# A change to a kernel

A Trainium2 kernel in raw Bass. Each change is traced through the code before it is run; then its result is given, and at the end why.

## The inputs

From the reference program:

~~~python
D_MODEL = 1024
BATCH = 1
SEQ = 1024
DEPTH = 2
CHUNK = 64
N_META = 16
Q_BLOCK = 128
HEAD_DIM = 64
DIFF_WIDTH = D_MODEL // 2
FOX_WIDTH = D_MODEL - DIFF_WIDTH
DIFF_HEADS = DIFF_WIDTH // (2 * HEAD_DIM)
FOX_HEADS = FOX_WIDTH // HEAD_DIM
ROT_DIM = HEAD_DIM // 4
ROPE_THETA = 500000.0
RMS_EPS = 1e-6
SUBLN_EPS = 1e-5
COL_SIZES = (DIFF_WIDTH, DIFF_WIDTH, DIFF_WIDTH, DIFF_WIDTH,
             FOX_WIDTH, FOX_WIDTH, FOX_WIDTH, FOX_HEADS, FOX_WIDTH)
D_IN = 4 * DIFF_WIDTH + 4 * FOX_WIDTH + FOX_HEADS
DEPTH_2 = 1
CTX_LEN = 256
GRID_W = 64
RET_W = D_MODEL // 2
RET_HEADS = 4
RET_HEAD_DIM = RET_W // RET_HEADS
FOURIER_W = D_MODEL - RET_W
FOURIER_GROUPS = 4
FOURIER_GROUP_DIM = FOURIER_W // FOURIER_GROUPS
MIX_W = RET_W + FOURIER_W
IN_W = 4 * RET_W + FOURIER_W
D_FF = ((8 * D_MODEL // 3 + 127) // 128) * 128
CONV_WIDTH = 3
CHUNK_2 = 128
ROPE_BASE = 10000.0
NORM_EPS = 1e-6
N_MOD = 6
_drawn_inputs = setup_inputs
def setup_inputs(seed=0):
    out = dict(first_inputs(seed))
    for name, value in second_inputs(seed + 1).items():
        if name != "x":
            out[name + "_2"] = value
    return out
def setup_inputs(seed=0):
    import zlib
    import numpy as np
    out = dict(_drawn_inputs(seed))
    spreads = {}
    factors = {'forget_bias': 3.333, 'subln_gain': 5.236, 'conv_b_2': 5.707}
    for name, (base, spread) in spreads.items():
        noise = np.random.default_rng([zlib.crc32(name.encode()), seed]).standard_normal(out[name].shape)
        drawn = base * np.exp(spread * noise) if base else spread * noise
        out[name] = __import__('jax').numpy.asarray(drawn.astype(out[name].dtype))
    for name, factor in factors.items():
        out[name] = (out[name] * factor).astype(out[name].dtype)
    return out
~~~

## The kernel

This version passes the check below. Parts that the changes do not touch are left out, as marked.

~~~python
from contextlib import ExitStack
import numpy as np
import concourse.bass as bass
from concourse import mybir
F32 = mybir.dt.float32
F32R = mybir.dt.float32r
ALU = mybir.AluOpType
ACT = mybir.ActivationFunctionType
AX = mybir.AxisListType
SEQ = 1024
NM = 16
L = SEQ + NM
# ... lines 13 to 16 left out
LAM_INIT = [0.8 - 0.6 * float(np.exp(-0.3 * l)) for l in range(2)]
# ... lines 18 to 46 left out
    def take(self, key, freed_by, among, but=None):
        return self.hold(key, freed_by, min((b for b in among if b != but), key=lambda b: self.taken[b]))
    def hold(self, key, freed_by, b):
        before, self.freed[b] = self.freed[b], freed_by
# ... lines 51 to 62 left out
def build(nc, A, S, O):
    ctx = ExitStack()
    with ctx:
# ... lines 66 to 76 left out
        AH = sb("AH", [128, KT, L], F32R)
        AL = sb("AL", [128, KT, L], F32R)
# ... lines 79 to 83 left out
        SM = sb("SM", [128, 64])[:, :]
        COLS = sb("COLS", [128, 96])[:, :]
        with ExitStack() as first_block:
# ... lines 87 to 96 left out
            GT, OTt, TMP, FIN = (own(n, [128, L])[:, :] for n in ("GT", "OTt", "TMP", "FIN"))
# ... lines 98 to 104 left out
        HT = top[:, 0:8192].rearrange("p (a b) -> p a b", a=8)
# ... lines 106 to 109 left out
        HM = OTt[:, 0:1024]
        JK = TMP[:, 0:1024]
# ... lines 112 to 114 left out
        RSTD = SM[:, 8:26]
# ... lines 116 to 120 left out
        hs, os_, xs, ada, adap = S["hs"], S["os"], S["xs"], S["ada"], S["adap"]
# ... lines 122 to 152 left out
        LAT = [[Vf[:, 0:1024], Vf[:, 1024:2048]], [TMP[:, 0:1024], FIN[:, 0:1024]]]
# ... lines 154 to 189 left out
        PLAN, WI = [], {}
        def weight(key, src, split=True):
            WI[key] = len(PLAN)
            PLAN.append((src, split))
        def ada_weight(i):
            c, kk = i // 2, i % 2
            weight(("ada", i), A["w_ada_2"][0][512 * kk:512 * kk + 512, 256 * c:256 * c + 256].rearrange("(k p) n -> p k n", p=128), False)
# ... lines 197 to 237 left out
        SPLITS = [w for w, (_, split) in enumerate(PLAN) if split]
        TURN = {w: i for i, w in enumerate(SPLITS)}
        NEXT = {w: n for w, n in zip(SPLITS, SPLITS[1:])}
        def slot32(w):
            return w % 2
        def split_slot(w):
            return TURN[w] % 2
        BLOCKS = [[(6, 7), (4, 5), (2, 3), (0, 1), (8,)], [(6, 7), (4, 5), (2, 3), (0, 1)]]
        def width(j):
            return NM if j == 8 else NM + 128 * (j + 1)
        def region(j, m):
            if j == 7:
                return 1520 * m
            return 1536 * m + (240 if j == 3 else 0)
        def region_banks(j, m):
            a = region(j, m)
            return range(a // 512, (a + width(j) - 1) // 512 + 1)
        def parts(l, g, bi):
            blk = BLOCKS[l][bi]
            tiles = [8] if blk == (8,) else [8] + list(range(blk[1] + 1))
            return [tiles[0:1]] + [tiles[i:i + 2] for i in range(1, len(tiles), 2)]
        def maps(g):
            return range(2) if g >= 4 else range(1)
        TMP_FREED, P_SLOT, P_FREED, ST_SLOT, ST_FREED, PT_SLOT, PT_FREED, PT_SIDE, T2_SLOT = ({} for _ in range(9))
        def projections(l, g, kind):
            steps = [("split", NEXT[WI[l, g, kind]])]
            for ci in range(3):
                steps += chunk(g, kind, ci)
                if ci == 0 and (l, g, kind) in ADA_OF:
                    steps.append(("late", 1, ("ada", ADA_OF[l, g, kind])))
            if kind == "v":
                steps += [("late", 2 + 2 * quad, ("turn_v", g, quad)) for quad in range(3)]
            if kind == "f":
                steps += [("late", 2 + 5 * i, ("forget", i)) for i in range(4)]
            return steps
        def chunk(g, kind, ci):
            steps = [("unit", g, kind, ci, k) for k in range(KT)]
            if kind in "qk" and g < 4:
# ... lines 276 to 283 stand in the diff
            groups = [[] for _ in range(8)]
            now = [-1]
            def put(share, *step):
                if step[0] == "scores" and step[2] == 7:
                    now[0] += 1
                groups[now[0]].append((step, share))
            def w(j):
                return width(j) / 1040.0
            def js(g, bi):
                return [(g, j) for j in reversed(blocks[bi])]
            for gj in js(0, 0):
                put(6, "scores", *gj)
                put(3, "exp", *gj)
                put(3, "norm", *gj)
            for i, (g, bi) in enumerate(seq):
                new = js(*seq[i + 1]) if i + 1 < len(seq) else []
                if new:
                    put(1 + 2 * w(new[0][1]), "scores", *new[0])
                turns = [(m, n) for m in maps(g) for n in range(len(parts(l, g, bi)))]
                first_exp = 1 if g < 4 else len(parts(l, g, bi)) - 1
                for k, (m, n) in enumerate(turns):
                    put(3 if k == len(turns) - 1 else 1.5, "tr", g, bi, m, n)
                    if k == min(first_exp, len(turns) - 1) and new:
                        put(1, "exp", *new[0])
                if len(new) > 1:
                    put(1 + 3 * w(new[1][1]), "scores", *new[1])
                put(2, "av", g, bi)
                if new:
                    put(1, "norm", *new[0])
                if len(new) > 1:
                    put(2 * w(new[1][1]), "exp", *new[1])
                if bi == len(blocks) - 1:
                    if g < 4:
# ... lines 317 to 322 left out
        def attention_order(l):
            windows = [first_projections(l)] + [[st for g, kind in window for st in projections(l, g, kind)] for window in SLICES[1:]]
# ... lines 325 to 333 left out
            def unit(w):
                while w:
# ... lines 336 to 340 left out
                    if st[0] == "unit":
# ... lines 342 to 348 left out
            while unit(windows[0]):
                pass
            for g in range(8):
                w = windows[g + 1]
                total = sum(s for _, s in groups[g]) * (0.8 if g == 7 else 1.0)
                n_units = sum(1 for st in w if st[0] == "unit")
                given, shares, reloaded = 0, 0.0, 0
                for step, share in groups[g]:
                    if step[0] == "scores" and step[1] < 4 and ("rope_end", step[1], "k", 2) not in done:
                        flush(("rope_end", step[1], "k", 2))
                    if step[0] == "av" and ("turn_v", step[1], 2) not in done:
                        while w and w[0][0] == "unit" and w[0][2] == "v":
                            given += unit(w)
                        flush(("turn_v", step[1], 2))
                    if step == ("gate", 7):
                        while unit(w):
# ... lines 365 to 367 left out
                    while given < min(n_units, n_units * shares / total):
                        given += unit(w)
                    if g == 7 and not w and step[0] in ("tr", "av", "norm") and reloaded < 7:
                        steps.append(("reload", reloaded))
                        reloaded += 1
                while unit(w):
# ... lines 374 to 378 left out
        for l in range(2):
# ... lines 380 to 383 left out
            for st in STEPS[l]:
# ... lines 385 to 390 left out
                elif st[0] == "exp":
# ... lines 392 to 397 left out
                elif st[0] == "tr":
# ... lines 399 to 413 left out
                elif st[0] == "unit" and st[4] == 7:
# ... lines 415 to 418 left out
                elif st[0] == "rope":
# ... lines 420 to 429 left out
        squared, root, logged, rstd = count("squared"), count("root"), count("logged"), count("rstd")
        scaled, fill_tr, fill_hi, fill_lo, fill_tb = count("scaled"), count("fill_tr"), count("fill_hi"), count("fill_lo"), count("fill_tb")
        lat_hi = count("lat_hi")
        gemm_mm, proj_out = count("gemm_mm"), count("proj_out")
        ff, ff_exp = count("ff"), count("ff_exp")
        rope_mm, rope_sin, rope_cos, roped, qk_hi, qk_lo = (count("rope_mm"), count("rope_sin"), count("rope_cos"), count("roped"),
                                                            count("qk_hi"), count("qk_lo"))
# ... lines 437 to 476 left out
        def tr(e, out, in_):
# ... lines 478 to 481 left out
        def tensor_fill(e, tag, tiles, freed_by):
            for gi in range(0, len(tiles), 4):
                for k in range(KT):
# ... lines 485 to 488 left out
                    for i, x in enumerate(tiles[gi:gi + 4]):
# ... lines 490 to 492 left out
                        m = tr(e, bank(b)[:, o:o + r], x[:, 128 * k:128 * k + 128])
                        o += r
                    m.then_inc(*fill_tr.mark((tag, gi, k)))
        def tensor_norm_fill(e, l, p, among=range(8)):
            tiles = LAT[p % 2] if l == "lat" else [FFN_TILES[t] for t in PAIRS[p]] if l == "ffn" else [SCALED[l][t] for t in PAIRS[p]]
            for t in PAIRS[p]:
                e.wait_ge(*scaled.at((l, t)))
            for k in range(KT):
# ... lines 501 to 503 left out
                for i, x in enumerate(tiles):
                    r = x.shape[0]
                    m = tr(e, bank(b)[:, 128 * i:128 * i + r], x[:, 128 * k:128 * k + 128])
# ... lines 507 to 520 left out
        def tensor_attention(e, l):
# ... lines 522 to 527 left out
            def step_unit(g, kind, ci, k):
# ... lines 529 to 549 left out
            def step_fill(p):
                tensor_norm_fill(e, l, p)
            def step_ada(i):
                w = WI["ada", i]
                s = slot32(w)
                b = turn_bank(("ada", i), (ada_copied, i))
# ... lines 556 to 561 left out
            def step_rope(g, kind, ci):
# ... lines 563 to 566 left out
                b = turn_bank(("rope",) + key, (rope_sin, key))
                e.wait_ge(*proj_out.at(key))
                mm(e, bank(b)[:, 0:n], rotm, TMP[:, c:c + n], True, True).then_inc(*rope_mm.mark(key))
            def step_turn_v(g, quad):
# ... lines 571 to 573 left out
                for i, t in enumerate(range(4 * quad, min(4 * quad + 4, 9))):
                    cc, n = (NM + 128 * t, 128) if t < 8 else (0, NM)
                    m = tr(e, bank(b)[0:n, 128 * i:128 * i + 128], TMP[:, cc:cc + n])
# ... lines 577 to 629 left out
            def step_tr(g, bi, m, n):
# ... lines 631 to 638 left out
                for i, t in enumerate(part):
                    for jj, j in enumerate(blk):
# ... lines 641 to 644 left out
                        x = tr(e, bank(b)[0:kr, 256 * i + 128 * jj:256 * i + 128 * jj + rows], P[0:rows, P_SLOT[l, g, j, m], ka:ka + kr])
# ... lines 646 to 666 left out
            def step_fin2(g):
                for ci, (c, n) in enumerate(FIN_CH[l]):
                    b = turn_bank(("fin", l, g, ci), (fin_ms, (l, g, ci)))
                    e.wait_ge(*fin_sq.at((l, g)))
                    mm(e, bank(b)[:, 0:n], ones, FIN[:, c:c + n], True, True).then_inc(*fin_mm.mark((l, g, ci)))
            do = {"unit": step_unit, "fill": step_fill, "ada": step_ada, "rope": step_rope, "turn_v": step_turn_v, "scores": step_scores, "tr": step_tr,
                  "av": step_av, "fin2": step_fin2}
            for st in STEPS[l]:
                if st[0] in do:
                    do[st[0]](*st[1:])
# ... lines 677 to 750 left out
        def tensor_mixer(e):
# ... lines 752 to 756 left out
            def turn(h, what, half, after, src):
# ... lines 758 to 761 left out
                for i in range(4):
                    m = tr(e, bank(b)[:, 128 * i:128 * i + 128], src(i))
# ... lines 764 to 935 left out
        N_TILES = [HT[:, t, :] for t in range(8)] + [HM[0:NM, :]]
        FIN_CH = [CH, [(NM, 352), (NM + 352, 336), (NM + 688, 336)]]
        OUT_COLS = [[NM + 128 * t for t in range(8)] + [0], [NM + 128 * t for t in range(8)]]
        PAIRS = [(0, 1), (2, 3), (4, 5), (6, 7), (8,)]
        PAIR_ORDER = [4, 0, 1, 2, 3]
        PAIR_AT = [(2 * 128 * p + NM, 256) for p in range(4)] + [(0, NM)]
        SCALED = [N_TILES, [Vf[:, 0:1024], Vf[:, 1024:2048], GT[:, 0:1024], FIN[:, 0:1024]] * 2 + [N_TILES[8]]]
# ... lines 943 to 958 left out
        def scalar(e):
            done = [0]
            def split_to(w):
                while done[0] < len(SPLITS) and SPLITS[done[0]] <= w:
                    v = SPLITS[done[0]]
                    s, t = slot32(v), split_slot(v)
                    if done[0] >= 2:
                        c, k = W_OVER.get(SPLITS[done[0] - 2], (w_lo, v))
                        e.wait_ge(*c.at(k))
                    e.wait_ge(*w_in[s].at(v))
                    e.activation(WH[:, t, :], W32[:, s, :], ACT.Copy).then_inc(*w_hi.mark(v))
                    done[0] += 1
            def statistics(tag, tiles, ready, cols, junk):
                r = 128
                for i, x in enumerate(tiles):
                    r = x.shape[0]
                    for c, k in ready(i):
                        e.wait_ge(*c.at(k))
                    if squared.n:
                        e.wait_ge(squared.sem, squared.n)
                    e.activation(junk[0:r, :], x, ACT.Square, accum_out=cols[0:r, i:i + 1]).then_inc(*squared.mark((tag, i)))
                e.wait_ge(*squared.at((tag, len(tiles) - 1)))
                e.activation(cols[0:r, :], cols[0:r, :], ACT.Sqrt, scale=1.0 / D, bias=EPS[0:r, :]).then_inc(*root.mark(tag))
            def fill(tag, tiles, gain, bias=None, tb=None):
                at_, n = 0, 0
                for gi in range(0, len(tiles), 4):
                    tot = sum(rows for rows, _ in tiles[gi:gi + 4])
                    c = tiles[gi][1]
                    for k in range(KT):
                        b = banks.place.get((tag, gi, k), 0)
                        e.wait_ge(*fill_tr.at((tag, gi, k)))
                        if bias is None:
                            e.activation(AH[:, k, c:c + tot], bank(b)[:, 0:tot], ACT.Copy, scale=gain(k)).then_inc(*fill_hi.mark((tag, gi, k)))
                        else:
                            if n >= 2:
                                e.wait_ge(*fill_lo.at((tag, gi, k - 2) if k >= 2 else (tag, gi - 4, k + 6)))
                            e.activation(tb[:, n % 2, 0:tot], bank(b)[:, 0:tot], ACT.Identity, scale=gain(k), bias=bias(k)).then_inc(
                                *fill_tb.mark((tag, gi, k)))
                            n += 1
            def norm_stats(l, p):
                def ready(i):
# ... lines 1000 to 1006 stand in the diff
                    b = banks.place.get((l, p, k), 0)
# ... lines 1008 to 1013 stand in the diff
                        split_to(WI[l, 0, "k"])
                    if 1 <= i < 4:
                        norm_fill(l, PAIR_ORDER[i - 1])
            def attention(l):
                def qk_free(g, kind):
                    if g >= 2:
                        for m in range(2):
                            e.wait_ge(*score_mm[m].at((l, g - 2, BLOCKS[l][-1][0])))
                def step_split(w):
                    split_to(w)
                def step_fill(p):
                    norm_fill(l, p)
                def step_set_up():
                    e.wait_ge(*const_in[1].at("all"))
                    e.activation(eyer[:, :, :].rearrange("p a b -> p (a b)"), MASKF[:, 0:256], ACT.Copy)
                    e.activation(maskr[:, :, :].rearrange("p a b -> p (a b)"), MASKF[:, 256:640], ACT.Copy)
                    e.activation(selr[:, :, :].rearrange("p a b -> p (a b)"), SELF, ACT.Copy).then_inc(*const_split.mark(0))
                    e.wait_ge(*cs_in.at(0))
                    e.activation(CT, CS, ACT.Exp, scale=-1.0).then_inc(*lam_a.mark("cs"))
                    for i in range(2):
                        e.wait_ge(*lam_v.at((i, 1)))
                        e.activation(SM[:, 4:6], SM[:, 2:4], ACT.Exp).then_inc(*lam_a.mark(i))
                def step_forget(i):
                    if i == 0:
                        e.wait_ge(*ff.at((l, 1)))
                        e.activation(AF, AF, ACT.Exp, scale=-1.0).then_inc(*ff_exp.mark((l, 0)))
                    elif i == 1:
                        e.wait_ge(*ff.at((l, 4)))
                        e.activation(UF, UF, ACT.Ln).then_inc(*ff_exp.mark((l, 1)))
                    elif i == 2:
                        e.wait_ge(*ff.at((l, "sum")))
                        e.activation(C2[0:8, :], AF, ACT.Copy)
                        e.activation(C2[64:72, :], AF, ACT.Copy).then_inc(*ff_exp.mark((l, 2)))
                def step_unit(g, kind, ci, k):
# ... lines 1048 to 1074 left out
                def step_rope_end(g, kind, ci):
# ... lines 1076 to 1081 left out
                def step_exp(g, j):
# ... lines 1083 to 1090 left out
                            e.wait_ge(*NAMED[what].at(k))
                        e.activation(P[0:rows, P_SLOT[u], 0:W], PSf[0:rows, o:o + W], ACT.Exp, bias=st[:, 0:1], accum_out=st[:, 1:2]).then_inc(
                            *exped.mark(u))
                def step_tr(g, bi, m, n):
                    key = (l, g, bi, m, n)
                    if PT_SIDE[key] != "act":
                        return
                    b = banks.place.get(("pt",) + key, 0)
                    e.wait_ge(*pt_mm.at(key))
                    if PT_FREED[l, g, bi, m]:
                        what, k = PT_FREED[l, g, bi, m]
                        e.wait_ge(*NAMED[what].at(k))
                    o, i = pt_evac(l, g, bi, parts(l, g, bi)[n], PT_SLOT[l, g, bi, m], b)
                    e.activation(o, i, ACT.Copy).then_inc(*pt_act.mark(key))
                def step_fin1(g):
                    a = FIN_CH[l][0][0]
                    if g:
                        e.wait_ge(*fin.at((l, g - 1)))
                    e.wait_ge(*av_out.at((l, g, len(BLOCKS[l]) - 1)))
                    e.activation(FIN[:, a:L], OTt[:, a:L], ACT.Square).then_inc(*fin_sq.mark((l, g)))
                def step_fin2(g):
                    a = FIN_CH[l][0][0]
                    e.wait_ge(*fin_ms.at((l, g, 2)))
                    e.activation(FIN[:, a:L], FIN[:, a:L], ACT.Ln).then_inc(*fin_log.mark((l, g, 0)))
                    e.wait_ge(*fin_log.at((l, g, 0)))
                    e.activation(FIN[:, a:L], FIN[:, a:L], ACT.Exp, scale=-0.5).then_inc(*fin_log.mark((l, g, 1)))
                def step_reload(g):
                    c, n = (0, L) if l == 0 else (NM, SEQ)
                    if g == 0:
                        e.wait_ge(*gemm_mm.at((l, 7, "g", 2)))
                    if g < 7:
                        e.wait_ge(*o_in[g % 2].at((l, g)))
                    else:
# ... lines 1124 to 1130 stand in the diff
                        do[st[0]](*st[1:])
            def out_splits(name):
                for q in range(4):
                    if name == ("out", 1) and q == 1:
                        ctx_stats()
                        gates()
                    if name == ("out", 1) and q == 2:
                        e.wait_ge(*mod.at(2))
                        fill("ctx", [(128, 0), (128, 128)], lambda k: G1[:, 1, k:k + 1], lambda k: B1[:, 1, k:k + 1], TBc)
                    for kk in range(2):
                        split_to(WI[name, q, kk] + ((q, kk) < (3, 1)))
                    if name == ("out", 1) and q == 2:
                        decays()
            def ctx_stats():
                e.wait_ge(*o_lo.at((1, 7)))
                statistics("ctx", XC, lambda t: [(xc_in[t], 0)], RSTD[:, 16:18], JK2)
            def gates():
                e.wait_ge(*lg_v.at(1))
                e.activation(K2[:, 8:16], K2[:, 8:16], ACT.Exp, scale=-1.0).then_inc(*lam_a.mark(("lg", 0)))
                e.wait_ge(*lg_v.at(4))
                e.activation(K2[:, 16:24], K2[:, 16:24], ACT.Ln).then_inc(*lam_a.mark(("lg", 1)))
            def decays():
                e.wait_ge(*dec_in.at(0))
                e.wait_ge(*lg_v.at("end"))
                for dr in range(2):
                    for h in range(4):
                        lg = LG[:, 4 * dr + h:4 * dr + h + 1]
                        e.activation(ZE[:, 4 * dr + h, :], DEC[:, 4 * dr:4 * dr + 4], ACT.Exp, scale=lg).then_inc(*dec_exp.mark(("ze", dr, h)))
                        e.activation(XI[:, h, dr, :], DEC[:, 8 + 128 * dr:136 + 128 * dr], ACT.Exp, scale=lg).then_inc(*dec_exp.mark(("xi", dr, h)))
                for h in range(4):
                    if h:
                        e.wait_ge(*dm_v.at(h - 1))
                    e.activation(E1, DEC[:, 264:392], ACT.Exp, scale=LG[:, h:h + 1]).then_inc(*dm_exp.mark((h, 0)))
                    e.activation(E2, DEC[:, 392:520], ACT.Exp, scale=LG[:, 4 + h:5 + h]).then_inc(*dm_exp.mark((h, 1)))
            def final_stats(p):
                statistics(("fin", p), [HT[:, t, :] for t in PAIRS[p]], lambda i: [(out_added, (("out", 1), 3, p))], RSTD[:, 2 * p:2 * p + 2], JK2)
            def lat_stats(p):
                statistics(("lat", p), [HT[:, t, :] for t in PAIRS[p]], lambda i: [(fg_mul, PAIRS[p][i])], RSTD[:, 8 + 2 * p:10 + 2 * p], JK2)
# ... lines 1169 to 1176 left out
            def between_blocks():
# ... lines 1178 to 1181 left out
                for q in range(4):
                    split_to(WI["ctx", q, 1])
# ... lines 1184 to 1186 left out
                    split_to(WI["ctx", q, 1] + 1)
# ... lines 1188 to 1191 left out
            def mixer():
                turns = [None, None]
                def project(h, kind, ci):
                    c, n = CH2[ci]
                    if (ci == 0 and (h or kind not in "qk")) or (ci == 1 and h == 0 and kind == "k"):
                        split_to(WI["mix", h, kind] + 1)
# ... lines 1198 to 1209 left out
                split_to(WI["mix", 0, "k"])
# ... lines 1211 to 1215 left out
                for h in range(4):
# ... lines 1217 to 1221 left out
                    else:
                        split_to(WI["fou", 0] + 1)
# ... lines 1224 to 1242 left out
            def fourier():
# ... lines 1244 to 1250 left out
                for g in range(4):
                    split_to(WI["fou", g] + 1)
# ... lines 1253 to 1261 left out
                    if g == 3:
                        split_to(WI["dft", 1])
# ... lines 1264 to 1271 left out
                split_to(WI["out2", 0, 0])
                for i in range(5):
# ... lines 1274 to 1276 left out
                    if i == 3:
                        split_to(WI["out2", 0, 1])
# ... lines 1279 to 1281 left out
                for q in range(4):
                    for kk in range(2):
                        split_to(WI["out2", q, kk] + ((q, kk) < (3, 1)))
                    for p in range(4 if q < 3 else 0):
                        mix_squares(q, p)
                def mix_root(p):
                    e.wait_ge(*mix_v.at(("sum", p)))
                    r = RSTD[:, 2 * p:2 * p + 2]
                    e.activation(r, r, ACT.Sqrt, scale=1.0 / D, bias=EPS).then_inc(*root.mark(("mix", p)))
                def sum_stats(p):
                    statistics(("mix2", p), [MX[:, t, :] for t in PAIRS[p]], lambda i: [(mix_v, ("add", PAIRS[p][i]))], RSTD[:, 8 + 2 * p:10 + 2 * p], JF)
# ... lines 1293 to 1302 left out
                split_to(WI["up", 0, 0])
                ffn_fill(1)
                split_to(WI["up", 0, 1])
# ... lines 1306 to 1328 left out
            def ffn():
                e.wait_ge(*cw_in.at(0))
                for j in range(FT):
                    for ab, ci in UP_ORDER[j]:
                        if ci == 0 if j else (ab, ci) == (1, 1):
                            split_to(WI["up", j, ab] + 1)
# ... lines 1335 to 1351 left out
                for half in range(2):
                    for k in range(FT):
                        if k % 2 == 0:
                            split_to(WI["down", half, k] + 1)
# ... lines 1356 to 1365 left out
                        if half and 1 <= k <= 8:
# ... lines 1367 to 1370 left out
                            e.activation(Jf[:, 0:512], F_OUT[t], ACT.Square, accum_out=RSTD[:, t:t + 1]).then_inc(*end_sq.mark((t, 0)))
# ... lines 1372 to 1376 left out
                for t in range(8):
# ... lines 1378 to 1380 left out
                    e.activation(Jf[:, 512:1024], bank(banks.place.get(("down", 1, t), 0)), ACT.Square, accum_out=RSTD[:, 8 + t:9 + t]).then_inc(
                        *end_sq.mark((t, 1)))
                    e.wait_ge(*end_v.at(("sum", t)))
                    r = RSTD[:, t:t + 1]
# ... lines 1385 to 1405 left out
        def vector(e):
            done = [0]
            def split_to(w):
                while done[0] < len(SPLITS) and SPLITS[done[0]] <= w:
                    v = SPLITS[done[0]]
                    s, t = slot32(v), split_slot(v)
                    e.wait_ge(*w_hi.at(v))
                    e.tensor_tensor(WL[:, t, :], W32[:, s, :], f(WH[:, t, :]), ALU.subtract).then_inc(*w_lo.mark(v))
                    done[0] += 1
# ... lines 1415 to 1417 left out
            def fill(tag, tiles, gain, tb=None, xh=AH, xl=AL):
                n = 0
                for gi in range(0, len(tiles), 4):
                    tot = sum(rows for rows, _ in tiles[gi:gi + 4])
                    c = tiles[gi][1]
                    for k in range(KT):
                        b = banks.place.get((tag, gi, k), 0)
                        hi, lo = xh[:, k, c:c + tot], xl[:, k, c:c + tot]
                        if tb is None:
                            e.wait_ge(*fill_hi.at((tag, gi, k)))
                            e.scalar_tensor_tensor(lo, bank(b)[:, 0:tot], gain(k), f(hi), ALU.mult, ALU.subtract).then_inc(*fill_lo.mark((tag, gi, k)))
                        else:
                            tv = tb[:, n % 2, 0:tot]
                            e.wait_ge(*fill_tb.at((tag, gi, k)))
                            e.tensor_copy(hi, tv).then_inc(*fill_hi.mark((tag, gi, k)))
                            e.wait_ge(*fill_hi.at((tag, gi, k)))
                            e.tensor_tensor(lo, tv, f(hi), ALU.subtract).then_inc(*fill_lo.mark((tag, gi, k)))
                            n += 1
            def norm_scale(l, p):
                t0, n = PAIRS[p][0], len(PAIRS[p])
                r = NM if t0 == 8 else 128
                inverse((l, p), RSTD[:, t0:t0 + n], r)
                e.wait_ge(*rstd.at((l, p)))
                if l and p in (2, 3):
                    e.wait_ge(*fill_tr.at((l, p - 2, 7)))
                for t in PAIRS[p]:
                    e.tensor_scalar(SCALED[l][t], N_TILES[t], RSTD[0:r, t:t + 1], None, ALU.mult).then_inc(*scaled.mark((l, t)))
            def norm_fill(l, p):
                c, n = PAIR_AT[p]
                for k in range(KT):
                    b = banks.place.get((l, p, k), 0)
                    hi, lo = AH[:, k, c:c + n], AL[:, k, c:c + n]
                    e.wait_ge(*fill_hi.at((l, p, k)))
# ... lines 1451 to 1460 stand in the diff
                        split_to(WI[l, 0, "k"])
                    if 1 <= i < 4:
                        norm_fill(l, PAIR_ORDER[i - 1])
            def attention(l):
                def step_split(w):
                    split_to(w)
                def step_fill(p):
                    norm_fill(l, p)
                def step_ada(i):
                    b = banks.place.get(("ada", i), 0)
                    e.wait_ge(*ada_mm.at(WI["ada", i]))
                    if i >= 2:
                        e.wait_ge(*ada_out[i % 2].at(i - 2))
                    e.tensor_copy(AST[:, i % 2, :], bank(b)[:, 0:256]).then_inc(*ada_copied.mark(i))
                def step_set_up():
                    e.wait_ge(*lam_in.at(0))
                    for i in range(2):
                        if i:
                            e.wait_ge(*lam_v.at((0, 3)))
                        e.tensor_tensor(LAMP, LAMT[:, i, 0:4:2, :], LAMT[:, i, 1:4:2, :], ALU.mult).then_inc(*lam_v.mark((i, 0)))
                        e.wait_ge(*lam_v.at((i, 0)))
                        e.tensor_reduce(SM[:, 2:4], LAMP, AX.X, ALU.add).then_inc(*lam_v.mark((i, 1)))
                        e.wait_ge(*lam_a.at(i))
                        e.tensor_tensor(SM[:, 6:7], SM[:, 5:6], SM[:, 4:5], ALU.subtract).then_inc(*lam_v.mark((i, 2)))
                        e.wait_ge(*lam_v.at((i, 2)))
                        e.tensor_scalar(LB[:, i:i + 1], SM[:, 6:7], -LAM_INIT[i], None, ALU.add).then_inc(*lam_v.mark((i, 3)))
                    e.wait_ge(*lam_a.at("cs"))
                    e.tensor_scalar(CT, CT, 1.0, None, ALU.add).then_inc(*lam_v.mark(("cs", 1)))
                    e.wait_ge(*lam_v.at(("cs", 1)))
                    e.reciprocal(CT, CT).then_inc(*lam_v.mark(("cs", 2)))
                    e.wait_ge(*lam_v.at(("cs", 2)))
                    e.tensor_tensor(CS, CS, CT, ALU.mult).then_inc(*lam_v.mark(("cs", 3)))
                def step_forget(i):
# ... lines 1494 to 1519 left out
                def step_unit(g, kind, ci, k):
# ... lines 1521 to 1533 left out
                def step_rope(g, kind, ci):
                    c, n = CH[ci]
                    key = (l, g, kind, ci)
                    b = banks.place.get(("rope",) + key, 0)
                    e.wait_ge(*rope_mm.at(key))
                    e.tensor_tensor(T2[:, T2_SLOT[key], 0:n], bank(b)[:, 0:n], sinT[:, c:c + n], ALU.mult).then_inc(*rope_sin.mark(key))
                def step_rope_add(g, kind, ci):
# ... lines 1541 to 1545 left out
                def step_rope_end(g, kind, ci):
# ... lines 1547 to 1591 left out
                def step_tr(g, bi, m, n):
# ... lines 1593 to 1605 left out
                        e.tensor_copy(PT[:, pt, part[0], :], bank(b)[:, 0:256])
                        e.tensor_copy(PT[:, pt, part[1], 128:256], bank(b)[:, 384:512]).then_inc(*pt_dve.mark(key))
                def step_av(g, bi):
                    blk = BLOCKS[l][bi]
                    meta = blk == (8,)
                    nq = NM if meta else 256
                    q0 = 0 if meta else NM + 128 * blk[0]
                    b = banks.place.get(("av", l, g, bi), 0)
                    e.wait_ge(*av_mm.at((l, g, bi)))
                    if bi == 0:
                        if g:
                            e.wait_ge(*o_stored.at((l, g - 1)))
                        elif l:
                            e.wait_ge(*fill_tr.at((1, 4, 7)))
                    e.tensor_copy(OTt[:, q0:q0 + nq], bank(b)[:, 0:nq]).then_inc(*av_out.mark((l, g, bi)))
                def step_fin2(g):
                    for ci, (c, n) in enumerate(FIN_CH[l]):
                        b = banks.place.get(("fin", l, g, ci), 0)
                        e.wait_ge(*fin_mm.at((l, g, ci)))
                        e.tensor_scalar(FIN[:, c:c + n], bank(b)[:, 0:n], 1.0 / 128, 1e-5, ALU.mult, ALU.add).then_inc(*fin_ms.mark((l, g, ci)))
                    a, b = FIN_CH[l][0][0], L
                    e.wait_ge(*fin_log.at((l, g, 1)))
                    e.scalar_tensor_tensor(OTt[:, a:b], OTt[:, a:b], COLS[:, 16 + l:17 + l], FIN[:, a:b], ALU.mult, ALU.mult).then_inc(*fin.mark((l, g)))
                def step_gate(g):
                    sc = 0.5 * (1.0 - LAM_INIT[l]) if g < 4 else 0.5
                    c, n = (0, L) if l == 0 else (NM, SEQ)
                    if g < 4:
                        e.wait_ge(*fin.at((l, g)))
                    else:
                        e.wait_ge(*av_out.at((l, g, len(BLOCKS[l]) - 1)))
                    e.scalar_tensor_tensor(OTt[:, c:c + n], OTt[:, c:c + n], sc, GT[:, c:c + n], ALU.mult, ALU.mult).then_inc(*gated.mark((l, g)))
                def step_reload(g):
                    c, n = (0, L) if l == 0 else (NM, SEQ)
# ... lines 1639 to 1645 stand in the diff
                    if st[0] in do:
                        do[st[0]](*st[1:])
            def out(l):
                name = ("out", l)
                def add(q, p):
                    c = slice(256 * q, 256 * q + 256)
                    b = banks.place.get((name, q, p), 0)
                    e.wait_ge(*out_mm.at((name, q, p)))
                    if p < 4:
                        if q == 0:
                            for t in (2 * p, 2 * p + 1):
                                e.wait_ge(*tile_in[t].at(1 + l))
                        o = HT[:, 2 * p:2 * p + 2, c]
                        e.tensor_tensor(o, o, bank(b).rearrange("p (a b) -> p a b", a=2), ALU.add).then_inc(*out_added.mark((name, q, p)))
                    else:
                        if q == 0:
                            e.wait_ge(*tile_in[8].at(1))
                        e.tensor_tensor(HM[0:NM, c], HM[0:NM, c], bank(b)[0:NM, 0:256], ALU.add).then_inc(*out_added.mark((name, q, p)))
                for q in range(4):
                    if l == 1 and q == 1:
                        inverse("ctx", RSTD[:, 16:18])
                        e.wait_ge(*rstd.at("ctx"))
                        for t in range(2):
                            e.tensor_scalar(XC[t], XC[t], RSTD[:, 16 + t:17 + t], None, ALU.mult).then_inc(*scaled.mark(("ctx", t)))
                        modulation()
                    if l == 1 and q == 2:
                        fill("ctx", [(128, 0), (128, 128)], None, TBc, CAH, CAL)
                    for kk in range(2):
                        split_to(WI[name, q, kk] + ((q, kk) < (3, 1)))
                    if q < 3:
                        for p in range(len(OUT_COLS[l]) // 2 + len(OUT_COLS[l]) % 2):
                            add(q, p)
# ... lines 1678 to 1683 left out
            def final_scale(p):
                inverse(("fin", p), RSTD[:, 2 * p:2 * p + 2])
# ... lines 1686 to 1688 left out
                for t in PAIRS[p]:
                    x = HT[:, t, :]
                    e.scalar_tensor_tensor(x, x, RSTD[:, t:t + 1], FG, ALU.mult, ALU.mult).then_inc(*fg_mul.mark(t))
            def lat_scale(p):
                inverse(("lat", p), RSTD[:, 8 + 2 * p:10 + 2 * p])
# ... lines 1694 to 1696 left out
                for i, t in enumerate(PAIRS[p]):
                    e.tensor_scalar(LAT[p % 2][i], HT[:, t, :], RSTD[:, 8 + t:9 + t], None, ALU.mult).then_inc(*scaled.mark(("lat", t)))
# ... lines 1699 to 1703 left out
            def between_blocks(add):
# ... lines 1705 to 1711 left out
                for q in range(4):
                    split_to(WI["ctx", q, 1])
# ... lines 1714 to 1716 left out
                    split_to(WI["ctx", q, 1] + 1)
# ... lines 1718 to 1766 left out
            def mixer():
                def project(h, kind, ci):
                    c, n = CH2[ci]
                    if (ci == 0 and (h or kind not in "qk")) or (ci == 1 and h == 0 and kind == "k"):
                        split_to(WI["mix", h, kind] + 1)
# ... lines 1772 to 1798 left out
                split_to(WI["mix", 0, "k"])
# ... lines 1800 to 1806 left out
                for h in range(4):
# ... lines 1808 to 1846 left out
                    else:
                        split_to(WI["fou", 0] + 1)
# ... lines 1849 to 1874 left out
            def fourier():
# ... lines 1876 to 1887 left out
                for g in range(4):
                    split_to(WI["fou", g] + 1)
# ... lines 1890 to 1896 left out
                split_to(WI["dft", 1])
# ... lines 1898 to 1901 left out
                split_to(WI["out2", 0, 0])
                for i in range(5):
# ... lines 1904 to 1910 left out
                    if i == 3:
                        split_to(WI["out2", 0, 1])
                    if i:
                        lo(3 + i, FTt[:, i - 1, :])
                for q in range(4):
                    for kk in range(2):
                        split_to(WI["out2", q, kk] + ((q, kk) < (3, 1)))
                    for p in range(4 if q < 3 else 0):
                        mix_evict(q, p)
                def mix_sum(p):
                    mix_evict(3, p)
                    e.tensor_reduce(RSTD[:, 2 * p:2 * p + 2], SQ[:, 2 * p:2 * p + 2, :], AX.X, ALU.add).then_inc(*mix_v.mark(("sum", p)))
                def mix_add(p):
                    inverse(("mix", p), RSTD[:, 2 * p:2 * p + 2])
                    e.wait_ge(*rstd.at(("mix", p)))
                    e.wait_ge(*mix_dve.at((3, p)))
                    for t in PAIRS[p]:
                        x = MX[:, t, :]
                        e.wait_ge(*tile_in[t].at("xl"))
                        e.scalar_tensor_tensor(x, x, RSTD[:, t:t + 1], XL[:, t % 4, :], ALU.mult, ALU.add).then_inc(*mix_v.mark(("add", t)))
                def mix_scale(p):
                    inverse(("mix2", p), RSTD[:, 8 + 2 * p:10 + 2 * p])
                    e.wait_ge(*rstd.at(("mix2", p)))
                    for t in PAIRS[p]:
                        e.tensor_scalar(FFN_TILES[t], MX[:, t, :], RSTD[:, 8 + t:9 + t], None, ALU.mult).then_inc(*scaled.mark(("ffn", t)))
# ... lines 1936 to 1945 left out
                split_to(WI["up", 0, 0])
                ffn_fill(1)
                split_to(WI["up", 0, 1])
# ... lines 1949 to 1966 left out
            def ffn():
                e.wait_ge(*cw_in.at(0))
                for j in range(FT):
                    for ab, ci in UP_ORDER[j]:
                        if ci == 0 if j else (ab, ci) == (1, 1):
                            split_to(WI["up", j, ab] + 1)
# ... lines 1973 to 1996 left out
                for half in range(2):
                    for k in range(FT):
                        if k % 2 == 0:
                            split_to(WI["down", half, k] + 1)
# ... lines 2001 to 2017 left out
                for t in range(8):
                    r = RSTD[:, t:t + 1]
                    e.wait_ge(*end_sq.at((t, 1)))
                    e.tensor_tensor(r, r, RSTD[:, 8 + t:9 + t], ALU.add).then_inc(*end_v.mark(("sum", t)))
# ... lines 2022 to 2027 left out
                    e.scalar_tensor_tensor(XLf[:, t, :], G[:, t, :], r, XLf[:, t, :], ALU.mult, ALU.add).then_inc(*end_v.mark(("add", t)))
# ... lines 2029 to 2038 left out
        def gpsimd(e):
            def attention(l):
                c, n = (0, L) if l == 0 else (NM, SEQ)
                for st in STEPS[l]:
                    if st[0] == "ada":
# ... lines 2044 to 2046 left out
                    elif st[0] == "rope":
# ... lines 2048 to 2062 left out
                    elif st[0] == "reload" and st[1] < 7:
# ... lines 2064 to 2071 left out
                        e.dma_start((FIN if g % 2 else TMP)[:, c:c + n], os_[g][:, c:c + n]).then_inc(*o_in[g % 2].landed((l, g)))
# ... lines 2073 to 2081 left out
            def gate_rows(dst, tmp, i):
                e.dma_start(dst, ada[0:1, 1024 * i:1024 * i + 1024].broadcast_to([128, 1024])).then_inc(*ga_in.landed((i, "row")))
# ... lines 2084 to 2109 left out
            e.dma_start(ada, GR[0:2, :, :].rearrange("p a b -> p (a b)")).then_inc(*gates_out.landed(0))
# ... lines 2111 to 2137 left out
            def residual(p):
                for t in PAIRS[p]:
# ... lines 2140 to 2300 left out
SCRATCH = {"hs": (L, D), "os": (8, 128, L), "xs": (SEQ, D), "ada": (2, 2 * D), "adap": (2, 128, 6 * D)}
def kernel(**inputs):
# ... lines 2303 to 2308 left out
    S = {n: nc.dram_tensor(f"s_{n}", s, F32, kind="Internal").ap() for n, s in SCRATCH.items()}
# ... lines 2310 to 2313 left out
~~~

## The check

Each version is built for the chip and then run in the instruction-level simulator with its race detector on. The run must end, and the outputs must be finite and agree with the reference within bounds. A version can fail by a data race, a semaphore race, a deadlock, NaN or inf, wrong values, a read of memory that it has not written, or a refusal by the build. The simulator fills memory that was never written with NaN and refuses most reads of bytes that still belong to an earlier tile. The race detector takes semaphore waits and drains, with what follows from them, as order. Queue order serves between TensorE's matmuls and transposes, except in the row-tile case below; on another engine it does not order a compute instruction's write after an earlier compute instruction's read, whatever the distance. It also counts as data races, when nothing orders them, two engines on one PSUM bank and 32-partition quadrant, reads included; two matmuls from different row tiles of one tiling mode into one bank and quadrant; and two Pool instructions in which different Q7 cores both read or both write the same 16 partitions, the cores being counted from each operand's start partition. A wait on an engine's compute instruction covers its earlier compute instructions. Most reads of SBUF or PSUM bytes last written under another tensor's name are refused, padding included.

## Change 1, to the kernel above

~~~diff
--- before.py
+++ after.py
@@ -276,8 +276,11 @@
                 steps += [("late", n, (what, g, kind, ci)) for n, what in ((2, "rope"), (4, "rope_add"), (7 if g == 0 else 9, "rope_end"))]
             return steps
         def first_projections(l):
+            if l == 0:
+                return (chunk(0, "q", 0) + [("fill", 2), ("stats", 3)] + chunk(0, "k", 0) + chunk(0, "q", 1) + [("fill", 3)] + chunk(0, "k", 1)
+                        + [("set_up",)] + chunk(0, "q", 2) + [("split", NEXT[WI[l, 0, "k"]])] + chunk(0, "k", 2) + projections(l, 0, "f") + projections(l, 0, "v"))
             return (chunk(0, "q", 0) + [("fill", 2)] + chunk(0, "k", 0) + [("fill", 3)] + chunk(0, "q", 1) + chunk(0, "q", 2)
-                    + [("split", NEXT[WI[l, 0, "k"]])] + chunk(0, "k", 1) + [("set_up",)] * (l == 0) + chunk(0, "k", 2) + projections(l, 0, "f") + projections(l, 0, "v"))
+                    + [("split", NEXT[WI[l, 0, "k"]])] + chunk(0, "k", 1) + chunk(0, "k", 2) + projections(l, 0, "f") + projections(l, 0, "v"))
         def attention_steps(l):
             blocks = BLOCKS[l]
             seq = [(g, bi) for g in range(8) for bi in range(len(blocks))]
@@ -1000,7 +1003,7 @@
                     t = PAIRS[p][i]
                     return [(x_in[p], PAIRS[p][-1])] if l == 0 else [(out_added, (("out", 0), 3, t // 2))]
                 t0, n = PAIRS[p][0], len(PAIRS[p])
-                statistics((l, p), [N_TILES[t] for t in PAIRS[p]], ready, RSTD[:, t0:t0 + n], JK)
+                statistics((l, p), [N_TILES[t] for t in PAIRS[p]], ready, RSTD[:, t0:t0 + n], FIN[:, 0:1024] if (l, p) == (0, 3) else JK)
             def norm_fill(l, p):
                 c, n = PAIR_AT[p]
                 for k in range(KT):
@@ -1008,6 +1011,17 @@
                     e.wait_ge(*fill_tr.at((l, p, k)))
                     e.activation(AH[:, k, c:c + n], bank(b)[:, 0:n], ACT.Copy, scale=COLS[:, 8 * l + k:8 * l + k + 1]).then_inc(*fill_hi.mark((l, p, k)))
             def norm(l):
+                if l == 0:
+                    norm_stats(0, 4)
+                    norm_stats(0, 0)
+                    norm_fill(0, 4)
+                    norm_stats(0, 1)
+                    norm_fill(0, 0)
+                    split_to(WI[0, 0, "q"])
+                    norm_fill(0, 1)
+                    norm_stats(0, 2)
+                    split_to(WI[0, 0, "k"])
+                    return
                 for i, p in enumerate(PAIR_ORDER):
                     norm_stats(l, p)
                     if i == 3:
@@ -1124,7 +1138,9 @@
                         e.wait_ge(*gated.at((l, 7)))
                     src = OTt if g == 7 else FIN if g % 2 else TMP
                     e.activation(AH[:, g, c:c + n], src[:, c:c + n], ACT.Copy).then_inc(*o_hi.mark((l, g)))
-                do = {"split": step_split, "unit": step_unit, "fill": step_fill, "set_up": step_set_up, "forget": step_forget, "rope_end": step_rope_end, "exp": step_exp, "tr": step_tr,
+                def step_stats(p):
+                    norm_stats(l, p)
+                do = {"split": step_split, "unit": step_unit, "fill": step_fill, "stats": step_stats, "set_up": step_set_up, "forget": step_forget, "rope_end": step_rope_end, "exp": step_exp, "tr": step_tr,
                       "fin1": step_fin1, "fin2": step_fin2, "reload": step_reload}
                 for st in STEPS[l]:
                     if st[0] in do:
@@ -1451,10 +1467,20 @@
                     e.scalar_tensor_tensor(lo, bank(b)[:, 0:n], COLS[:, 8 * l + k:8 * l + k + 1], f(hi), ALU.mult, ALU.subtract).then_inc(
                         *fill_lo.mark((l, p, k)))
             def norm(l, add=None):
-                if add:
-                    add(0)
+                if l == 0:
+                    norm_scale(0, 4)
+                    norm_scale(0, 0)
+                    norm_fill(0, 4)
+                    norm_scale(0, 1)
+                    norm_fill(0, 0)
+                    split_to(WI[0, 0, "q"])
+                    norm_fill(0, 1)
+                    norm_scale(0, 2)
+                    split_to(WI[0, 0, "k"])
+                    return
+                add(0)
                 for i, p in enumerate(PAIR_ORDER):
-                    if add and i < 4:
+                    if i < 4:
                         add(i + 1)
                     norm_scale(l, p)
                     if i == 3:
@@ -1639,7 +1665,9 @@
                     src = OTt if g == 7 else FIN if g % 2 else TMP
                     e.wait_ge(*o_hi.at((l, g)))
                     e.tensor_tensor(AL[:, g, c:c + n], src[:, c:c + n], f(AH[:, g, c:c + n]), ALU.subtract).then_inc(*o_lo.mark((l, g)))
-                do = {"split": step_split, "unit": step_unit, "fill": step_fill, "set_up": step_set_up, "ada": step_ada, "forget": step_forget, "rope": step_rope, "rope_add": step_rope_add, "rope_end": step_rope_end,
+                def step_stats(p):
+                    norm_scale(l, p)
+                do = {"split": step_split, "unit": step_unit, "fill": step_fill, "stats": step_stats, "set_up": step_set_up, "ada": step_ada, "forget": step_forget, "rope": step_rope, "rope_add": step_rope_add, "rope_end": step_rope_end,
                       "turn_v": step_turn_v, "scores": step_scores, "norm": step_norm, "tr": step_tr, "av": step_av, "fin2": step_fin2,
                       "gate": step_gate, "reload": step_reload}
                 for st in STEPS[l]:
~~~

### Trace

1. Hunks in order.
 - `first_projections`: for l=0 the order becomes q0, fill 2, stats 3, k0, q1, fill 3, k1, set_up, q2, split, k2. It was q0, fill 2, k0, fill 3, q1, q2, split, k1, set_up, k2. The l=1 order is unchanged.
 - `norm_stats`: the squares of (0,3) go to `FIN[:, 0:1024]` instead of `JK` = `TMP[:, 0:1024]`.
 - scalar `norm`: l=0 is written out, with stats of pair 3 removed.
 - scalar `do`: `stats` is added.
 - vector `norm`: l=0 is written out, with scale of pair 3 removed. `add(0)` is now unconditional for l=1.
 - vector `do`: `stats` calls `norm_scale`.

2. Queue orders in the norm phase.
 - ACT runs stats 4, stats 0, fill 4, stats 1, fill 0, split q, fill 1, stats 2, split k.
 - DVE runs scale 4, scale 0, fill 4, scale 1, fill 0, split q, fill 1, scale 2, split k.
 - `PAIR_ORDER` is [4,0,1,2,3], and the old loop filled positions 0 to 2, that is 4, 0, 1. The set and order of fills is unchanged, so TensorE's norm part still matches.

3. Does the first trip block? ACT's fill 4 waits `fill_tr.at((0,4,k))`. TensorE gives that after `scaled.at((0,8))`, and DVE marks that in scale 4, which needs only the root of pair 4. DVE then does scale 0, which needs the root of pair 0, and ACT produces that before its fill 4. DVE's fill 4 waits `fill_hi`, marked by ACT's fill 4. Every edge points to something earlier in its queue, so no cycle forms.

4. Middle trip: ACT's fill 0 comes after stats 1, and DVE's fill 0 after scale 1. TensorE needs banks back for pair 0 and later, and `fill_lo` of pair 4 is marked by DVE before scale 1. Last trip: stats 2 on ACT comes after fill 1, and scale 2 on DVE comes after its fill 1. DVE waits the root, and ACT does not wait DVE in stats. This is clear of a cycle.

5. The splits: q and k are the first two entries, and `if done[0] >= 2` is false for both, so ACT waits only `w_in`. DVE waits `w_hi`. The (0,"k") split on each side closes the norm phase. The issue order of x and weight loads is left out. Two weight slots exist and both are needed first, so no printed line makes x_in[3] depend on a later weight.

6. `stats` step: ACT runs fill 2, stats 3, then k0. DVE runs fill 2, scale 3, then k0. TensorE's printed `do` has no `stats`, and `if st[0] in do` skips it. It meets fill 3 after q1 and waits `scaled.at((0,6))` and (0,7). Those come from scale 3, earlier in DVE's order than k0. ACT's stats 3 waits only x_in[3] and its own `squared`. TensorE owes ACT nothing for that step, so it proceeds.

7. Scratch: why not TMP for pair 3? By then the projections write TMP columns (`mm(... TMP[:, c:c + n] ...)` reads q0 from there), so JK would destroy q0. FIN is an `own` [128, L] buffer of F32, and 1024 of its 1040 columns are used. SBUF is legal for an ACT output. Its next printed writer is `step_fin1(0)`, also ACT, after `av_out`. The squares are covered by `e.wait_ge(*squared.at(...))` before the Sqrt. The earlier content is not read by Square. Could a constant staged there (MASKF, SELF, LAMT, CS) be overwritten before set_up? Their placement is left out, so nothing printed shows an alias.

8. Does stats 2 in JK race with the projection's write of TMP? Before, the wait on pair 3's root came last. Now DVE's scale 2 waits the root of (0,2), which itself follows `squared` of (0,2). DVE enters attention after it. If ACT makes the write, ACT has itself waited `squared`. The removed pair 3 wait no longer matters to TMP, because pair 3 does not touch it.

9. RSTD: stats 3 writes columns 6:8 and `norm_scale` reads 6 and 7 after `inverse`. SM 2:8 in set_up is disjoint from SM 8:26. HT tiles 6 and 7 are scaled in place after the root, which follows their Square reads.

10. Chunk coverage: `FIN_CH[1]` splits at 368 and 704, and `FIN_CH[0]` is CH, whose definition is left out. With the same inner boundaries, q0 and k0 need columns up to 368, given by pairs 4, 0, 1 (to 528). q1 needs up to 704, and fill 2 gives up to 784. q2 and k2 need pair 3 and follow fill 3. Would TensorE at q1 wait on pair 3? Lines 529 to 549 are left out. A wait tied to pair 3 at ci 1 would hang, while a wait by column range would not. This cannot be settled from print.

11. TMP reuse: q and k of one ci share columns. The late steps after a g=0 chunk fall at +2, +4 and +7 units. k0 still follows q0, and its eviction is at the eighth unit, after `rope_end` of q0. Now k1 follows q1 and k2 follows q2 in the same way, with seven units before the eviction. Fill, set_up and split are not units. So the last reader of q1 (`rope_end` at +7) is issued before k1's write, and `TMP_FREED` is built from the same STEPS. This closes for all three chunks.

12. The split after q2: its slot is that of weight q, so it waits q's last matmul (W_OVER is left out). q2's eight units stand before it in all queues, and k2 uses the other slot. `("rope_end", g, "k", 2)` is still the last rope step before scores.

13. set_up: it stands at the same position on ACT and DVE. ACT waits `lam_v.at((i, 1))` and DVE waits `lam_a.at(i)` in alternation as before. It still follows fill 3 and k1's units, so a constant load that waits for the end of HT's transposes could still arrive. Scores come later than set_up.

14. HT lies in `top`, under buffers of attention. Tiles 6 and 7 now live past k0's `rope_end` and q1's units. Where the q/k high and low parts lie is left out. Vf, GT, OTt, TMP and FIN serve beside HT elsewhere (LAT, SCALED[1]), so they do not overlap it.

15. l=1: `add(0)` and then `add(i + 1)` for i<4 equal the old behaviour when `add` is given. Whether the call for l=1 passes it is not printed, but `norm_stats(1, p)` waits `out_added (("out",0),3,...)`. `add` must therefore have been run by DVE there.

16. Weighing: no printed line yields a fault. The riskiest new access is the Square into FIN, closed by FIN's first other printed use at `step_fin1` after `av_out`. Residual risk lies in the unseen TensorE wait at q1 and in unseen aliases of FIN and `top`. The forecast is a pass.

Verdict before the run: it passes the check (chance of passing: 77 in 100).

### Result

The version passed the check. It also gave the right result on a Trainium2 chip.

## Why change 1 passed

A near version failed with a data race:

~~~text
RaceCondition: Single-core race (core 0)
READ(TMP) without proper synchronization with prior op WRITE(TMP) which is Activation instruction #47, but this READ is only synchronized with Activation instructions through #45.
Prior Instruction I-19613 : ACT Activation wait:S[squared]>=7 out=[dt.float32@TMP_set:[[1040, 128], [1, 1024]], dt.float32@SM_set+14:[[64, 128], [1, 1]]] in=[dt.float32@top_set+6144:[[8768, 128], [1, 1024]], 0, 1, 0] func=ActivationFunctionType.Square  update:S[squared]++1
[cut]
~~~

From that version to this one:

~~~diff
--- before.py
+++ after.py
@@ -1004,5 +1004,5 @@
                     return [(x_in[p], PAIRS[p][-1])] if l == 0 else [(out_added, (("out", 0), 3, t // 2))]
                 t0, n = PAIRS[p][0], len(PAIRS[p])
-                statistics((l, p), [N_TILES[t] for t in PAIRS[p]], ready, RSTD[:, t0:t0 + n], JK)
+                statistics((l, p), [N_TILES[t] for t in PAIRS[p]], ready, RSTD[:, t0:t0 + n], FIN[:, 0:1024] if (l, p) == (0, 3) else JK)
             def norm_fill(l, p):
                 c, n = PAIR_AT[p]
~~~

The risky place is the moved `("stats", 3)`. It now runs after q0's eight units and before k0's, while q0's late steps (rope, rope_add, rope_end) fall among k0's units. TMP then still holds q0, which the rope matmul reads as `TMP[:, c:c + n]` after `e.wait_ge(*proj_out.at(key))`. `JK = TMP[:, 0:1024]` would put pair 3's squares over it.

The near version did that. In the message, Activation #47 writes TMP and reads `top_set+6144`, which is HT tile 6 (6 × 1024). Its accumulator goes to `SM_set+14`, RSTD column 6. `wait:S[squared]>=7` fits tile 6 as the eighth square. The TMP read is ordered only through #45. The reader is not named; likely it is a rope step of q0. A wait for #47 alone would not have kept the values, since q0 would already be overwritten.

The line `FIN[:, 0:1024] if (l, p) == (0, 3) else JK` moves the scratch to a separate buffer whose next printed use is `step_fin1`, much later. In the earlier passing kernel, JK was safe because stats of pair 3 stood in `norm(0)`, before any projection wrote TMP. The rule, that a write must be ordered with another engine's read of the same bytes, is the checker's, shown by the message.

The trace in hindsight. The forecast was right. Step 7 decided it: TMP holds q0 by then, "so JK would destroy q0", and FIN has no early printed user. Step 11 gives the rope timing that keeps q0 live. Step 10 left TensorE's wait at q1 open, and step 7 left staged constants under FIN open; the pass settles both for the checker, and the right result on the chip agrees. Steps 5, 12 and 14 leaned on left-out lines: the order of `SPLITS`, `W_OVER`, and the layout of `top`.

To carry over. When a statistics step moves from before a phase into it, check whether its throwaway output buffer holds live data at the new place; here TMP was free scratch before the projections and held q0 between q0 and k0.
